# A change to a kernel

A Trainium2 kernel in raw Bass. Each change is traced through the code before it is run; then its result is given, and at the end why.

## The inputs

From the reference program:

~~~python
D_MODEL = 2048
BATCH = 1
SEQ = 256
DEPTH = 2
N_MIXERS = 4
HEAD_DIM = 128
N_HEADS = D_MODEL // HEAD_DIM
N_KV_HEADS = 4
GROUP = N_HEADS // N_KV_HEADS
INNER = N_HEADS * HEAD_DIM
KV_WIDTH = N_KV_HEADS * HEAD_DIM
IDX_HEADS = 16
IDX_DIM = 64
DSA_TOPK = 256
MOBA_BLOCK = 256
MOBA_TOPK = 3
RET_HEADS = 8
RET_QK_DIM = D_MODEL // RET_HEADS
RET_V_DIM = 2 * RET_QK_DIM
RET_INNER = RET_HEADS * RET_V_DIM
RET_CHUNK = 128
Q_BLOCK = 128
ROPE_THETA = 10000.0
EPS = 1e-6
NEG = -1e30
A_WIDTHS = (INNER, KV_WIDTH, KV_WIDTH, INNER, IDX_HEADS * IDX_DIM, IDX_DIM, IDX_HEADS)
B_WIDTHS = (INNER, KV_WIDTH, KV_WIDTH, INNER)
C_WIDTHS = (RET_HEADS * RET_QK_DIM, RET_HEADS * RET_QK_DIM, RET_INNER, RET_INNER)
D_WIDTHS = (INNER, INNER, INNER, INNER, N_HEADS)
DEPTH_2 = 1
NSA_HEADS = 8
NSA_KV_HEADS = 2
NSA_GROUP = NSA_HEADS // NSA_KV_HEADS
NSA_DIM = NSA_HEADS * HEAD_DIM
NSA_KV_DIM = NSA_KV_HEADS * HEAD_DIM
CMP_BLOCK = 32
CMP_STRIDE = 16
SEL_BLOCK = 64
SEL_TOPK = 16
def setup_inputs(seed=0):
    out = dict(first_inputs(seed))
    for name, value in second_inputs(seed + 1).items():
        if name != "x":
            out[name + "_2"] = value
    return out
def setup_inputs(seed=0):
    import zlib
    import numpy as np
    out = dict(_drawn_inputs(seed))
    spreads = {}
    factors = {'a_norm': 2.769,
     'a_q_norm': 8.0,
     'a_k_norm': 8.0,
     'b_norm': 8.0,
     'b_q_norm': 8.0,
     'b_k_norm': 8.0,
     'norm1_w_2': 17.15,
     'dn_norm_w_2': 60.224,
     'cmp_pe_k_2': 200.0,
     'cmp_pe_v_2': 200.0,
     'norm2_w_2': 31.648,
     'norm_f_w_2': 21.952,
     'cmp_w1_k_2': 14.158,
     'cmp_w2_k_2': 14.779,
     'cmp_w1_v_2': 4.279,
     'cmp_w2_v_2': 3.425}
    for name, (base, spread) in spreads.items():
        noise = np.random.default_rng([zlib.crc32(name.encode()), seed]).standard_normal(out[name].shape)
        drawn = base * np.exp(spread * noise) if base else spread * noise
        out[name] = __import__('jax').numpy.asarray(drawn.astype(out[name].dtype))
    for name, factor in factors.items():
        out[name] = (out[name] * factor).astype(out[name].dtype)
    return out
~~~

## The kernel

This version passes the check below. Parts that the changes do not touch are left out, as marked.

~~~python
# ... lines 1 to 5 stand in the diff
F32 = mybir.dt.float32
F32R = mybir.dt.float32r
ALU = mybir.AluOpType
ACT = mybir.ActivationFunctionType
AX = mybir.AxisListType
P = 128
T = 256
TB = T // P
D = 2048
CH = 512
QK = 4
HK = 2
NC_D = D // CH
# ... lines 19 to 21 left out
KEEP = min(256, T // 4)
EPS = 1e-6
NEG = -1e30
REMOVED = -3e38
N2 = 8
NC2 = (T - 32) // 16 + 1
DH = 8
# ... lines 29 to 34 stand in the diff
PADC = 32
INDEX_COL = 5120
Q_COL, KV_COL, GATE_COL = 0, N2 * HD, N2 * HD + 6 * 2 * HD
DN_COL = GATE_COL + 3 * N2
Z_COL = DN_COL + 3 * DH * HD
AB_COL = Z_COL + DH * HD
MERGE_COL = AB_COL + 2 * DH
# ... lines 42 to 87 left out
class Signals:
# ... lines 89 to 97 left out
    def did(self, name, *key, by=1):
        sem, line = self.sem(name), SEMAPHORE_OF.get(name, name)
        self.count[line] += by
        assert (name,) + key not in self.value, (name, key)
        self.value[(name,) + key] = self.count[line]
        return sem, by
    def at(self, name, *key):
        sem = self.sem(name)
        if self.told is None:
            return sem, 1
        return sem, self.told[(name,) + key]
Chunk = namedtuple("Chunk", "name first quads parts width row0 k0 xs fresh taker tiles")
def weight_plan():
    chunks, at = [], 0
    def add(name, parts, taker, quads=4, row0=0, k0=0, xs="X", fresh=None, tiles=QK):
        nonlocal at
        chunks.append(Chunk(name, at, quads, parts, sum(p[2] for p in parts), row0, k0, xs, fresh, taker, tiles))
# ... lines 115 to 158 left out
def side_plan(chunks):
    by = {c.name: c for c in chunks}
# ... lines 161 to 163 left out
    first = lambda n: 4 * by[n].first
    after = lambda n: 4 * (by[n].first + by[n].quads)
# ... lines 166 to 187 left out
    for before, l in (("a", "b"), ("b", "c"), ("c", "d")):
# ... lines 189 to 235 left out
def tiles_of(buffer, ch, half):
    mine = buffer[:, half * HK:(half + 1) * HK, :]
    if ch.tiles == QK:
        return mine[:, :, 0:ch.width]
    n = ch.tiles // 2
    return mine.rearrange("p k n -> p (k n)")[:, 0:n * ch.width].rearrange("p (k n) -> p k n", k=n)
def sides_of(tasks, starts, visit, live):
    for name, *args in starts.get(visit, ()):
        if name in tasks:
            live.append(tasks[name](*args))
    for g in list(live):
        if next(g, "over") == "over":
            live.remove(g)
def memory(nc, ctx):
    M = Names()
    sb = lambda name, shape, dt=F32: ctx.enter_context(nc.sbuf_tensor(name, shape, dt))[tuple(slice(0, n) for n in shape)]
    M.X = sb("X", [P, TB, D])
    XH, XL = sb("XH", [P, D // P, T], F32R), sb("XL", [P, D // P, T], F32R)
    M.W = [sb(f"W{i}", [P, QK, CH]) for i in range(4)]
    M.WH = [sb(f"WH{i}", [P, QK, CH], F32R) for i in range(2)]
    M.WL = [sb(f"WL{i}", [P, QK, CH], F32R) for i in range(2)]
    bank = lambda name: ctx.enter_context(nc.psum_tensor(name, [P, CH], F32))
    M.ACC = [bank(f"ACC{t}") for t in range(TB)]
    M.TP = [bank(f"TP{i}") for i in range(2)]
    M.banks = ctx.enter_context(nc.psum_tensor("SCPV", [P, 4, CH], F32))[:, :, :]
    M.SC, M.PV = [M.banks[:, i, :] for i in range(2)], [M.banks[:, 2 + i, :] for i in range(2)]
    M.consts = sb("consts", [P, CONST_COLS])
    c = lambda n: M.consts[:, CONST_AT[n][0]:CONST_AT[n][1]]
    by_block = lambda n: c(n).rearrange("p (t w) -> p t w", t=TB)
    M.ident, M.causal = c("identity"), c("causal")
    M.cos, M.sin, M.cos_i, M.sin_i = by_block("cos"), by_block("sin"), by_block("cos_index"), by_block("sin_index")
    M.gains = sb("gains", [P, 4, D // P])
    M.ss, M.rs = sb("sums_of_squares", [P, 5, NC_D, TB]), sb("reciprocal_roots", [P, 5, TB])
    M.sq8, M.NM, M.SUM = sb("head_squares", [P, 16]), sb("maxima", [P, GRP, TB]), sb("denominators", [P, GRP, TB])
    M.rq = [sb(f"query_roots{g}", [P, TB, GRP]) for g in range(2)]
    M.small = sb("small_tables", [P, 8, TB * DH])
    M.NAR = sb("narrow", [P, TB, NAR])
    M.dn_norms, roots = sb("delta_norms", [P, 2, 8]), sb("root_steps", [P, 116])
    M.root_of, M.root_room, n = {}, {}, 0
    for name, size in dict(norm=TB, keys=8, queries=8, dn0=8, dn1=8, dn_out=16).items():
        M.root_of[name], M.root_room[name], n = roots[:, n:n + size], roots[:, n + size:n + 2 * size], n + 2 * size
    early = ExitStack()
    A = early.enter_context(nc.sbuf_tensor("arena", [P, 22720], F32))
# ... lines 279 to 286 left out
    M.G = [cut(1024 * i, TB, CH) for i in range(2)]
    M.QI, M.QIT = cut(0, TB, IH * ID), cut(2048, IH // 2, T)
    M.K, M.KT, M.V, M.Q = cut(4096, TB, CH), cut(5120, NKV, T), cut(6144, TB, CH), cut(7168, TB, D)
    M.TM, M.SQ = cut(11264, 2 * CH), cut(12288, 2 * CH)
    own_att = lambda at: (cut(at, GRP, T), [cut(at + 1024 + 384 * i, 3 * P) for i in range(2)], [cut(at + 1792 + 384 * i, 3 * P) for i in range(2)],
                          [cut(at + 2560 + 384 * i, 3 * P) for i in range(2)])
    M.att = own_att(13312)
    M.REL, M.SCORE, M.MASK = [cut(16640 + 384 * i, 3 * P) for i in range(4)], cut(18176, 3 * P), cut(18560, 3 * P)
    M.NT = {"a.kw": cut(6144, T), "c.nar": cut(12288, T)}
    M.KW, M.KI, M.WI, M.KIT, M.TOP = cut(18944, TB, ID + IH), cut(21200, TB, 2, 2 * ID), cut(19360, TB, IH), cut(21712, 2, T), cut(19648, TB, 8)
    M.tables = cut(19664, 4, TB, HD)
    M.QKG = cut(20688, 2, 2, HD)
    M.YT = [cut(1024 * c, HQ, T) for c in range(3)]
    M.m4 = []
# ... lines 301 to 307 left out
        for n, at in dict(TB=room[11], PB=room[11] + 256, LB=room[16], MB=room[16] + 256, SB=room[10]).items():
            m[n] = cut(at, TB, HQ, BK)
        M.m4.append(m)
    M.dn_squares = cut(9216, TB, DH * HD)
    M.RAW = [cut(9216 + 1024 * c, TB, CH) for c in range(3)]
    M.KV = cut(12288, TB, 6 * 2 * HD)
    M.OD, M.ZG = cut(15360, TB, DH * HD), cut(17408, TB, DH * HD)
    dn = {}
    at = 19456
    for n, size in dict(ones=P, tri=P, lower=P, levels=2 * P, blocks=P, small=6 * BK, conv=24 * 4, dt=DH, alog=DH).items():
        dn[n], at = cut(at, size), at + size
    M.dn, M.dn_consts = dn, cut(19456, 6 * P + 6 * BK)
    M.TM3 = cut(20848, 1024)
    M.MG0, M.MG1 = cut(0, TB, D), cut(9216, TB, D)
    M.HT, M.quarters = [cut(i * HD, HD) for i in range(2)], cut(2 * HD, 2 * NC2)
    M.W1, M.BL = cut(4096, 32, HD), cut(8192, 32, PADC)
    M.att3 = own_att(4096)
    M.BD, M.CP, M.CPT = cut(7424, 2, HQ, HD), cut(8448, TB, P), cut(8704, TB, P)
    M.Q2, M.KC = cut(9216, TB, N2 * HD), cut(11264, 4, T)
    M.ON = cut(17408, TB, N2 * HD)
    M.KS, M.KCT, M.GV4 = cut(19456, 4, T), cut(20480, 2 * PADC), cut(20544, 2 * P)
    M.CW, M.MC, M.NG = cut(21872, 2, HD + 32), cut(22192, TB * HQ * PADC + HQ + TB), cut(22454, HD)
    M.H1, M.GB = [cut(22582 + 30 * j, 2 * NC2) for j in range(2)], cut(22642, 3, TB, N2)
    M.GBS, M.CS = cut(22690, TB, HQ), cut(22698, TB * HQ)
    early.close()
    SG, H = [sb(f"SG{i}", [P, TB, CH]) for i in range(2)], [sb(f"H{i}", [P, TB, CH]) for i in range(2)]
# ... lines 334 to 339 stand in the diff
    nc, M, a, at, did = K.nc, K.M, K.a, K.at, K.did
    sp = nc.sync
    for ch in K.chunks:
        for q in range(ch.quads):
            n = ch.first + q
            if n < NC_D:
                cs = slice(n * CH, (n + 1) * CH)
                sp.dma_start(M.X[:, :, cs], a["x"][0, :, cs].rearrange("(t p) d -> p t d", p=P)).then_inc(*did(f"x_landed{n}", by=16))
            if n >= 4:
                sp.wait_ge(*at("weights_rest", n - 4, 1))
            row = ch.row0 + q * QK * P
            place = 0
            for w, col, width in ch.parts:
                src = a[w][0][row:row + ch.tiles * P, col:col + width].rearrange("(k p) n -> p k n", p=P)
                if ch.tiles != QK:
                    for half in range(2):
                        ks = slice(half * ch.tiles // 2, (half + 1) * ch.tiles // 2)
# ... lines 357 to 369 stand in the diff
    TP, SC, PV, ident = M.TP, M.SC, M.PV, M.ident
    emptied = {}
    def wait_empty(bank):
        if bank in emptied:
            pe.wait_ge(*at(*emptied[bank]))
    def turn(key, c):
        src, ready = K.turned[key]
        if ready(c):
            pe.wait_ge(*at(*ready(c)))
        for j in range(2):
            wait_empty(f"TP{j}")
            for k in range(2):
                for t in range(TB):
                    col = (2 * j + k) * P
                    ins = TR(TP[j][:, (2 * k + t) * P:(2 * k + t + 1) * P], src(c)[:, t, col:col + P], ident)
# ... lines 385 to 387 left out
    def keys(l):
        for _ in range(8):
# ... lines 390 to 409 left out
    def heads_attended(l, g, QT, PT, kt, vt):
        for i in range(GRP + 2):
            if i < GRP:
                b = i % 2
                wait_empty(f"SC{b}")
                MM(SC[b][:, 0:P], QT[:, i, 0:P], kt(0, P), start=True, stop=True)
                MM(SC[b][:, P:3 * P], QT[:, i, P:T], kt(0, T), start=True, stop=True).then_inc(*did("scores_multiplied", l, g, i))
# ... lines 417 to 426 left out
            if i >= 2:
# ... lines 428 to 433 left out
                MM(PV[b][:, HD:2 * HD], PT[b][:, 2 * P:3 * P], vt(1), start=False, stop=True).then_inc(*did("outputs_multiplied", l, g, h))
# ... lines 435 to 439 left out
        return (M.att if l in "ab" else M.att3)[2]
# ... lines 441 to 448 left out
    def index():
# ... lines 450 to 468 left out
        for h in range(IH):
# ... lines 470 to 473 left out
            MM(banks[b][:, P:3 * P], M.QIT[:, h // 2, P:T], M.KIT[:, h % 2, :], start=True, stop=True).then_inc(*did("index_scored", h))
            emptied[name] = ("index_taken", h)
            yield
    def dn_gates():
        for _ in range(5):
# ... lines 479 to 483 left out
        MM(TP[0][:, TB * DH:2 * TB * DH], M.dn["ones"], G, start=True, stop=True).then_inc(*did("dn_summed"))
# ... lines 485 to 497 left out
    def dn_norms(i, s):
        sc, pv, ones = SC[s], PV[s], M.dn["ones"]
        for _ in range(3):
            yield
        wait_empty(f"SC{s}")
# ... lines 503 to 508 left out
        for _ in range(5):
# ... lines 510 to 512 left out
        MM(pv[:, :], ones, K.dn_sq(s, 1), start=True, stop=True).then_inc(*did("dn_norm_rows", i, s))
        emptied[f"PV{s}"] = ("dn_normed", i, s)
        yield
    def dn(i):
# ... lines 517 to 520 left out
        part = lambda n: slice(BK * n, BK * (n + 1))
# ... lines 522 to 656 left out
    def compress(j):
        for _ in range(4):
            yield
        wait_empty(f"SC{j}")
# ... lines 661 to 675 left out
        MM(TP[j][:, 0:2 * NC2], M.HT[j], M.quarters, start=True, stop=True).then_inc(*did("hidden_summed", j))
# ... lines 677 to 702 left out
    def nsa_attend(g):
# ... lines 704 to 710 left out
        for t in range(TB):
            for h in range(HQ):
                c = (t * HQ + h) * PADC
                ins = MM(SC[0][:, c:c + PADC], QT[:, h, t * P:(t + 1) * P], M.KCT[:, g * PADC:(g + 1) * PADC], start=True, stop=True)
        ins.then_inc(*did("compressed_scored", g))
        emptied["SC0"] = ("compressed_masked", g)
        for _ in range(6):
# ... lines 718 to 720 left out
        for t in range(TB):
            ins = TR(TP[0][:, t * P:(t + 1) * P], M.CP[:, t, :], ident)
# ... lines 723 to 727 left out
        for t in range(TB):
            wait_empty(f"PV{t}")
            MM(PV[t][:, :], M.CPT[:, t, :], M.BD[:, g, :, :].rearrange("p h d -> p (h d)"), start=True, stop=True).then_inc(*did("compressed_outputs", g, t))
            emptied[f"PV{t}"] = ("compressed_stored", g, t)
        yield
        for b in (1, 2):
            kind = (3, 5)[b - 1]
            yield from heads_attended("c", (g, b), QT, PT, lambda t0, n: M.KS[:, 2 * (b - 1) + g, t0:t0 + n],
                                      lambda t: M.KV[:, t, kind * 2 * HD + g * HD:kind * 2 * HD + (g + 1) * HD])
# ... lines 737 to 744 stand in the diff
        w = K.width_of[name]
        pe.wait_ge(*at("acc_taken_act", name, 0))
        wait_empty("TP0")
        for t in range(TB):
            ins = TR(TP[0][:, t * w:(t + 1) * w], M.NT[name][0:w, t * P:(t + 1) * P], ident[0:w, 0:w])
        ins.then_inc(*did("narrow_transposed", name))
        emptied["TP0"] = ("narrow_taken", name)
        yield
    tasks["narrow"], tasks["second_turn"] = narrow, second_turn
    live, visit, taken = [], 0, [None] * TB
    for ch in K.chunks:
        hi, lo = M.hi[ch.xs], M.lo[ch.xs]
        if ch.tiles != QK:
            n, out = ch.first, M.ACC[0][0:ch.width, 0:T]
            pe.wait_ge(*at(*taken[0], 0))
# ... lines 760 to 766 stand in the diff
                    MM(out, WH[:, j, :], lo[:, k, :], start=False, stop=False)
                    ins = MM(out, WL[:, j, :], hi[:, k, :], start=False, stop=k == ch.tiles - 1)
                ins.then_inc(*did("multiplied", n, part // 2, part % 2))
                sides_of(tasks, K.starts, visit, live)
# ... lines 771 to 779 stand in the diff
                    pe.wait_ge(*at("turned", ch.fresh, 2 * q + half))
                for t in range(TB):
                    if q == 0 and half == 0 and taken[t]:
                        pe.wait_ge(*at(*taken[t], t))
                    out = M.ACC[t][:, 0:ch.width]
                    for k in range(half * HK, (half + 1) * HK):
                        x = ch.k0 + q * QK + k
                        hx, lx = hi[:, x, t * P:(t + 1) * P], lo[:, x, t * P:(t + 1) * P]
                        MM(out, hx, WH[:, k, 0:ch.width], start=q == 0 and k == 0, stop=False)
                        MM(out, hx, WL[:, k, 0:ch.width], start=False, stop=False)
                        ins = MM(out, lx, WH[:, k, 0:ch.width], start=False, stop=last and k == QK - 1)
                    ins.then_inc(*did("multiplied", n, half, t))
                    sides_of(tasks, K.starts, visit, live)
                    visit += 1
        taken = [("acc_taken_" + ch.taker, ch.name)] * TB
    assert not live
def act_program(K):
    nc, M, a, at, did = K.nc, K.M, K.a, K.at, K.did
    act = nc.scalar
    held = [None]
    def A(out, in_, func, **how):
        if func in (ACT.Exp, ACT.Ln):
            if held[0] != "log_exp":
                act.preload_act_table_set("natural_log_exp_and_others")
            held[0] = "log_exp"
        elif func in (ACT.Silu, ACT.Sigmoid, ACT.Gelu_apprx_tanh):
            held[0] = func
        return nc.scalar.activation(out, in_, func, **how)
    TP, SC, PV = M.TP, M.SC, M.PV
    rsx = {"a": 0, "b": 1, "c": 2, "d": 3}
    scale_of = lambda l, t: M.rs[:, rsx[l], t:t + 1]
    def turn(key, c):
        gain, hi, k0 = K.gain_of(key), M.hi[K.xs_of(key)], K.k0_of(key)
        for j in range(2):
            k = k0 + 4 * c + 2 * j
            act.wait_ge(*at("transposed", key, 2 * c + j))
            if gain is None:
                A(hi[:, k:k + 2, :].rearrange("p k t -> p (k t)"), TP[j][:, :], ACT.Copy).then_inc(*did("turned_hi", key, 2 * c + j))
            else:
                A(hi[:, k, :], TP[j][:, 0:T], ACT.Copy, scale=gain[:, k:k + 1])
                A(hi[:, k + 1, :], TP[j][:, T:2 * T], ACT.Copy, scale=gain[:, k + 1:k + 2]).then_inc(*did("turned_hi", key, 2 * c + j))
            yield
    def squares(l, c):
        i = "abcdf".index(l)
        if l == "f" and c == 0:
            act.preload_act_table_set("natural_log_exp_and_others")
            held[0] = "log_exp"
        if c:
            act.wait_ge(*at("squares_summed", l, c - 1))
        for t in range(TB):
            if l == "a":
                act.wait_ge(*at(f"x_landed{c}"))
            else:
                act.wait_ge(*at("acc_taken_dve", {"b": "a.o", "c": "b.o", "d": "c.o", "f": "d.p2c"}[l] + str(c), t))
            ins = A(M.SQ[:, t * CH:(t + 1) * CH] if l in "abc" else K.square_room[:, t, :], M.X[:, t, c * CH:(c + 1) * CH], ACT.Square, accum_out=M.ss[:, i, c, t:t + 1])
        ins.then_inc(*did("squares_summed", l, c))
        yield
    def roots(l):
        i = "abcdf".index(l)
        act.wait_ge(*at("mean_squares", l))
        A(M.rs[:, i, :], M.root_of["norm"], ACT.Ln).then_inc(*did("log_mean_squares", l))
        act.wait_ge(*at("log_mean_squares", l))
        A(M.rs[:, i, :], M.rs[:, i, :], ACT.Exp, scale=-0.5).then_inc(*did("root_estimates", l))
        yield
    def keys(l):
        act.wait_ge(*at("acc_taken_act", l + ".k", 1))
        A(M.SQ, M.K.rearrange("p t w -> p (t w)"), ACT.Square).then_inc(*did("keys_squared", l))
# ... lines 847 to 849 left out
        A(M.sq8[:, 0:8], M.root_of["keys"], ACT.Ln).then_inc(*did("key_logs", l))
        act.wait_ge(*at("key_logs", l))
        A(M.sq8[:, 0:8], M.sq8[:, 0:8], ACT.Exp, scale=-0.5).then_inc(*did("key_root_estimates", l))
        for _ in range(7):
            yield
        for j in range(2):
            act.wait_ge(*at("keys_transposed", l, j))
            A(M.KT[:, 2 * j:2 * j + 2, :].rearrange("p h t -> p (h t)"), TP[j][:, :], ACT.Copy).then_inc(*did("keys_turned", l, j))
            yield
    def queries(l, g):
        act.wait_ge(*at("acc_taken_act", f"{l}.q{g}", 1))
        A(M.SQ.rearrange("p (t w) -> p t w", t=TB), M.Q[:, :, g * CH:(g + 1) * CH], ACT.Square).then_inc(*did("queries_squared", l, g))
# ... lines 862 to 865 left out
        A(rq, M.root_of["queries"], ACT.Ln).then_inc(*did("query_logs", l, g))
        act.wait_ge(*at("query_logs", l, g))
        A(rq, rq, ACT.Exp, scale=-0.5).then_inc(*did("query_root_estimates", l, g))
        yield
    def queries_turned(l, g, QT):
        yield
        for j in range(2):
            act.wait_ge(*at("queries_transposed", l, g, j))
            A(QT[:, 2 * j:2 * j + 2, :].rearrange("p h t -> p (h t)"), TP[j][:, :], ACT.Copy).then_inc(*did("queries_turned", l, g, j))
            yield
    def heads_attended(l, g, att, store=None):
        QT, LG, PR, PT = att
        for i in range(GRP + 2):
            yield
            if 1 <= i <= GRP:
                h = i - 1
                act.wait_ge(*at("probs_transposed", l, g, h))
                A(PT[h % 2], TP[h % 2][:, 0:3 * P], ACT.Copy).then_inc(*did("probs_turned", l, g, h))
# ... lines 884 to 886 left out
            if i < GRP:
# ... lines 888 to 890 left out
                A(PR[b][:, P:3 * P], LG[b][:, P:3 * P], ACT.Exp, bias=M.NM[:, i, 1:2], accum_out=M.SUM[:, i, 1:2]).then_inc(*did("probs_exponentiated", l, g, i))
            yield
    def attend(l, g):
        yield from queries_turned(l, g, M.att[0])
        def store(h):
# ... lines 896 to 899 left out
            A(M.Q[:, 1, c:c + HD], PV[h % 2][:, HD:2 * HD], ACT.Copy, scale=M.SUM[:, h, 1:2]).then_inc(*did("outputs_taken", l, g, h))
        yield from heads_attended(l, g, M.att, store)
    def index():
        for j in range(IH // 4):
            act.wait_ge(*at("index_transposed", j))
            A(M.QIT[:, 2 * j:2 * j + 2, :].rearrange("p j t -> p (j t)"), TP[j % 2][:, :], ACT.Copy).then_inc(*did("index_turned", j))
            yield
        act.wait_ge(*at("index_transposed", 4))
        A(M.KIT.rearrange("p n t -> p (n t)"), TP[0][:, :], ACT.Copy).then_inc(*did("index_turned", 4))
        yield
        banks = SC + PV
        for h in range(IH):
# ... lines 912 to 914 left out
            A(M.REL[h % 4], banks[h % 4][:, 0:3 * P], ACT.Relu, scale=ID ** -0.5).then_inc(*did("index_taken", h))
            yield
    def dn_gates():
# ... lines 918 to 924 left out
        A(E1, E1, ACT.Exp, scale=-1.0).then_inc(*did("dn_rates_exp"))
# ... lines 926 to 930 left out
        nc.scalar.activation(E1, E1, ACT.Ln, bias=1.0).then_inc(*did("dn_rates_log"))
# ... lines 932 to 950 left out
        for _ in range(3):
# ... lines 952 to 961 left out
        for _ in range(3):
# ... lines 963 to 967 left out
        A(norms, norms, ACT.Exp, scale=-0.5).then_inc(*did("dn_norm_estimates", i, s))
        yield
    def dn(i):
        m, banks = M.m4[i], M.banks
        part = lambda n: slice(BK * n, BK * (n + 1))
# ... lines 973 to 1035 left out
    def dn_out():
        for i in range(2):
            act.wait_ge(*at("dn_outputs_taken", i, 1))
        A(K.dn_out_room, M.OD, ACT.Square).then_inc(*did("dn_out_squared"))
# ... lines 1040 to 1043 left out
        A(M.sq8, M.root_of["dn_out"], ACT.Ln).then_inc(*did("dn_out_logs"))
        act.wait_ge(*at("dn_out_logs"))
        A(M.sq8, M.sq8, ACT.Exp, scale=-0.5).then_inc(*did("dn_out_roots"))
        yield
    def compress_turn():
        yield
        for n in range(2):
            act.wait_ge(*at("compress_transposed", n))
            A(M.KC[:, 2 * n:2 * n + 2, :].rearrange("p h t -> p (h t)"), TP[n][:, :], ACT.Copy).then_inc(*did("compress_turned", n))
            yield
    def compress(j):
        for _ in range(6):
            yield
        act.wait_ge(*at("hidden_multiplied", j))
        A(M.HT[j], SC[j][:, 0:HD], ACT.Copy).then_inc(*did("hidden_taken", j))
# ... lines 1059 to 1064 left out
    def nsa_keys():
        yield
        for j in range(2):
            act.wait_ge(*at("nsa_keys_transposed", j))
            A(M.KS[:, 2 * j:2 * j + 2, :].rearrange("p h t -> p (h t)"), TP[j][:, :], ACT.Copy).then_inc(*did("nsa_keys_turned", j))
            yield
    def nsa_attend(g):
# ... lines 1072 to 1075 left out
        A(M.CP, M.CP, ACT.Exp).then_inc(*did("compressed_exponentiated", g))
        for _ in range(5):
            yield
        act.wait_ge(*at("compressed_transposed", g))
        A(M.CPT.rearrange("p t n -> p (t n)"), TP[0][:, 0:T], ACT.Copy).then_inc(*did("compressed_turned", g))
        yield
        yield
        for t in range(TB):
            act.wait_ge(*at("compressed_outputs", g, t))
            A(M.ON[:, t, g * CH:(g + 1) * CH], PV[t][:, :], ACT.Copy).then_inc(*did("compressed_stored", g, t))
# ... lines 1086 to 1094 left out
    def narrow(name):
        w, to = K.width_of[name], {"a.kw": M.KW, "c.nar": M.NAR}[name]
        yield
        act.wait_ge(*at("reciprocal_roots", name[0]))
# ... lines 1099 to 1103 left out
    def take(ch, t):
        l, name = ch.name[0], ch.name[2:]
        if ch.tiles != QK:
            if t == 1:
                act.wait_ge(*at("multiplied", ch.first, 1, 1))
                A(M.NT[ch.name][0:ch.width, :], M.ACC[0][0:ch.width, 0:T], ACT.Copy).then_inc(*did("acc_taken_act", ch.name, 0))
# ... lines 1110 to 1120 left out
        elif name.startswith("mg"):
            i = int(name[2])
            out, f = (M.MG0, M.MG1)[i // 4][:, t, (i % 4) * CH:(i % 4 + 1) * CH], ACT.Copy
        elif l == "c" and name[0] in "qkv":
            out, f = M.RAW["qkv".index(name[0])][:, t, :], ACT.Copy
        elif name[0] == "z":
            i = int(name[1])
            out, f = M.ZG[:, t, i * CH:(i + 1) * CH], ACT.Silu
        elif l == "d":
            out, f = M.SG[int(name[1:]) % 2][:, t, :], ACT.Silu
        elif name == "k":
            out, f = M.K[:, t, :], ACT.Copy
        elif name == "v":
            out, f = M.V[:, t, :], ACT.Copy
        elif name[0] == "q":
            g = int(name[1])
            out, f = M.Q[:, t, g * CH:(g + 1) * CH], ACT.Copy
        else:
            out, f = M.G[int(name[1]) % 2][:, t, :], ACT.Silu
        if t == 0:
            act.wait_ge(*at("reciprocal_roots", l))
            if K.room_of(ch.name):
                act.wait_ge(*at(*K.room_of(ch.name)))
        act.wait_ge(*at("multiplied", ch.first + ch.quads - 1, 1, t))
# ... lines 1145 to 1155 stand in the diff
    act.dma_start(M.gains[:, :, :], a["norm_gains"]).then_inc(*did("gains_landed", by=16))
    act.preload_act_table_set("natural_log_exp_and_others")
    held[0] = "log_exp"
    act.wait_ge(*at("gains_landed"))
    for n in range(2):
        for half, _ in enumerate(turn("x.a", n)):
            round_up(n, half)
    act.dma_start(M.consts[:, P:], a["consts"][:, P:]).then_inc(*did("consts_landed", by=16))
    act.dma_start(M.QKG.rearrange("p l n w -> p (l n w)"), a["qk_gains"].partition_broadcast(P)).then_inc(*did("qk_gains_landed", by=16))
    live, visit = [], 0
    for ch in K.chunks:
        for q in range(ch.quads):
            n = ch.first + q
            for half in range(2):
                for t in range(TB):
                    if q == ch.quads - 1 and half == 1 and ch.taker == "act":
                        take(ch, t)
                    sides_of(tasks, K.starts, visit, live)
                    visit += 1
# ... lines 1175 to 1191 stand in the diff
    TP, SC, PV = M.TP, M.SC, M.PV
    heads = lambda ap: ap.rearrange("p t (h w) -> p t h w", w=HD)
    def turn(key, c):
        gain, hi, lo, k0 = K.gain_of(key), M.hi[K.xs_of(key)], M.lo[K.xs_of(key)], K.k0_of(key)
        for j in range(2):
            k = k0 + 4 * c + 2 * j
            dve.wait_ge(*at("turned_hi", key, 2 * c + j))
            if gain is None:
                two = lambda x: x[:, k:k + 2, :].rearrange("p k t -> p (k t)")
                TT(two(lo), TP[j][:, :], two(hi).bitcast(F32), ALU.subtract).then_inc(*did("turned", key, 2 * c + j))
            else:
                STT(lo[:, k, :], TP[j][:, 0:T], gain[:, k:k + 1], hi[:, k, :].bitcast(F32), ALU.mult, ALU.subtract)
                STT(lo[:, k + 1, :], TP[j][:, T:2 * T], gain[:, k + 1:k + 2], hi[:, k + 1, :].bitcast(F32), ALU.mult, ALU.subtract).then_inc(*did("turned", key, 2 * c + j))
            yield
    def roots(l):
        i = "abcdf".index(l)
        for c in range(NC_D):
            dve.wait_ge(*at("squares_summed", l, c))
        sums, room = M.root_of["norm"], M.root_room["norm"]
        V.tensor_reduce(sums, M.ss[:, i].rearrange("p c t -> p t c"), AX.X, ALU.add).then_inc(*did("square_totals", l))
        dve.wait_ge(*at("square_totals", l))
        TS(sums, sums, 1.0 / D, EPS, ALU.mult, ALU.add).then_inc(*did("mean_squares", l))
        dve.wait_ge(*at("root_estimates", l))
        refine(sums, M.rs[:, i, :], room, "norm", l).then_inc(*did("reciprocal_roots", l))
        yield
# ... lines 1217 to 1229 left out
    def refine(x, y, room, *key):
        TT(room, y, y, ALU.mult).then_inc(*did("refined", 0, *key))
        dve.wait_ge(*at("refined", 0, *key))
        STT(room, room, -0.5, x, ALU.mult, ALU.mult).then_inc(*did("refined", 1, *key))
        dve.wait_ge(*at("refined", 1, *key))
        return STT(y, room, 1.5, y, ALU.add, ALU.mult)
# ... lines 1236 to 1248 left out
    def keys(l):
        yield
        dve.wait_ge(*at("keys_squared", l))
        sums, room = M.root_of["keys"], M.root_room["keys"]
        V.tensor_reduce(sums, M.SQ.rearrange("p (n w) -> p n w", w=HD), AX.X, ALU.add).then_inc(*did("key_square_sums", l))
        dve.wait_ge(*at("key_square_sums", l))
        TS(sums, sums, 1.0 / HD, EPS, ALU.mult, ALU.add).then_inc(*did("key_squares", l))
# ... lines 1256 to 1258 left out
        refine(sums, M.sq8[:, 0:8], room, "keys", l).then_inc(*did("key_roots", l))
# ... lines 1260 to 1267 left out
    def queries(l, g):
# ... lines 1269 to 1271 left out
        sums, room = M.root_of["queries"], M.root_room["queries"]
        V.tensor_reduce(sums, M.SQ.rearrange("p (n w) -> p n w", w=HD), AX.X, ALU.add).then_inc(*did("query_square_sums", l, g))
        dve.wait_ge(*at("query_square_sums", l, g))
        TS(sums, sums, HD * EPS, None, ALU.add).then_inc(*did("query_squares", l, g))
# ... lines 1276 to 1278 left out
        refine(sums, rq, room, "queries", l, g).then_inc(*did("query_roots", l, g))
        yield from rotate(heads(M.Q[:, :, g * CH:(g + 1) * CH]), M.tables[:, 0], M.tables[:, 1], GRP, HD, M.TM, ("queries", l, g))
        yield
    def heads_attended(l, g, att, mask, root, store):
        QT, LG, PR, PT = att
        for i in range(GRP + 2):
            yield
            if i < GRP:
# ... lines 1287 to 1291 left out
                STT(LG[b][:, P:3 * P], SC[b][:, P:3 * P], root(1, i), mask[:, P:3 * P], ALU.mult, ALU.add).then_inc(*did("scores_masked", l, g, i))
                dve.wait_ge(*at("scores_masked", l, g, i))
                V.tensor_reduce(M.NM[:, i, 0:1], LG[b][:, 0:P], AX.X, ALU.max, negate=True)
                V.tensor_reduce(M.NM[:, i, 1:2], LG[b][:, P:3 * P], AX.X, ALU.max, negate=True).then_inc(*did("scores_topped", l, g, i))
# ... lines 1296 to 1299 left out
            if i < GRP:
                dve.wait_ge(*at("probs_exponentiated", l, g, i))
                V.reciprocal(M.SUM[:, i, :], M.SUM[:, i, :]).then_inc(*did("denominators_inverted", l, g, i))
# ... lines 1303 to 1320 left out
    def index():
        dve.wait_ge(*at("narrow_taken", "a.kw"))
        dve.wait_ge(*at("index_rotated", 1))
        for _ in rotate(by_head(M.KW[:, :, 0:ID], 1), M.cos_i, M.sin_i, 1, ID, M.TM, ("index", 2)):
# ... lines 1325 to 1329 left out
        TS(M.WI, M.KW[:, :, ID:ID + IH], IH ** -0.5, None, ALU.mult).then_inc(*did("index_keys_roped"))
        for _ in range(IH // 4 + 1):
# ... lines 1332 to 1365 left out
    def dn_gates():
        by = lambda ap: ap.rearrange("p (t h) -> p t h", t=TB)
# ... lines 1368 to 1372 left out
        for _ in range(3):
# ... lines 1374 to 1380 left out
        for _ in range(4):
# ... lines 1382 to 1415 left out
    def dn_norms(i, s):
        sc, pv, y = SC[s], PV[s], M.YT[1][:, s * PH:(s + 1) * PH, :].rearrange("p h w -> p (h w)")
        sums, norms = M.root_of[f"dn{s}"], M.dn_norms[:, s, :]
        n = PH * TB
        for _ in range(4):
# ... lines 1421 to 1431 left out
        for _ in range(3):
# ... lines 1433 to 1436 left out
    def dn(i):
# ... lines 1438 to 1533 left out
        V.tensor_copy(m["STATE"], heads(PV[0][:, :])).then_inc(*did("dn_state", i))
# ... lines 1535 to 1540 left out
    def dn_out():
# ... lines 1542 to 1545 left out
        sums, room = M.root_of["dn_out"], M.root_room["dn_out"]
        V.tensor_reduce(sums, K.dn_out_room.rearrange("p t (h w) -> p (t h) w", w=HD), AX.X, ALU.add).then_inc(*did("dn_out_sums"))
        dve.wait_ge(*at("dn_out_sums"))
        TS(sums, sums, 1.0 / HD, EPS, ALU.mult, ALU.add).then_inc(*did("dn_out_squares"))
# ... lines 1550 to 1553 left out
        refine(sums, M.sq8, room, "dn_out").then_inc(*did("dn_out_inverse"))
# ... lines 1555 to 1570 left out
    def compress(j):
        dve.wait_ge(*at("compress_turned", 1))
        dve.wait_ge(*at("compress_weights_landed"))
        if j == 0:
            V.memset(M.BL[:, :, 2 * NC2:PADC], 0.0)
            V.tensor_reduce(M.quarters, M.ident.rearrange("p (j c) -> p c j", j=4)[:, 0:2 * NC2, :], AX.X, ALU.add).then_inc(*did("quarters_stacked"))
# ... lines 1577 to 1586 left out
    def compressed():
        V.memset(M.KCT, 0.0)
        V.memset(M.GV4, 0.0).then_inc(*did("hidden_cleared"))
# ... lines 1590 to 1596 left out
        for _ in range(3):
# ... lines 1598 to 1611 left out
    def nsa_attend(g):
        for _ in range(4):
# ... lines 1614 to 1619 left out
        STT(M.CP, SC[0][:, 0:TB * HQ * PADC].rearrange("p (t n) -> p t n", t=TB), HD ** -0.5, cmp_mask, ALU.mult, ALU.add).then_inc(*did("compressed_masked", g))
        dve.wait_ge(*at("compressed_masked", g))
        V.tensor_reduce(M.CS, cp, AX.X, ALU.max).then_inc(*did("compressed_maxima", g))
        dve.wait_ge(*at("compressed_maxima", g))
        TT(cp, cp, wide, ALU.subtract).then_inc(*did("compressed_topped", g))
# ... lines 1625 to 1627 left out
        V.tensor_reduce(M.CS, cp, AX.X, ALU.add).then_inc(*did("compressed_sums", g))
        dve.wait_ge(*at("compressed_sums", g))
        V.reciprocal(M.CS, M.CS).then_inc(*did("compressed_inverse", g))
# ... lines 1631 to 1636 left out
        for _ in range(6):
            yield
        scale = K.constant_root
# ... lines 1640 to 1654 left out
    def mixed(c):
        cs = slice(c * CH, (c + 1) * CH)
        dve.wait_ge(*at("acc_taken_dve", f"c.ud{c}", 1))
        TT(M.MG0[:, :, cs], M.MG0[:, :, cs], M.MG1[:, :, cs], ALU.add).then_inc(*did("mixed", c))
        yield
    def gained(c):
        dve.wait_ge(*at("final_gain_landed"))
        dve.wait_ge(*at("squares_summed", "f", c))
        x = M.X[:, :, c * CH:(c + 1) * CH]
        TT(x, x, M.NF[:, c * CH:(c + 1) * CH].unsqueeze(1).to_broadcast([P, TB, CH]), ALU.mult).then_inc(*did("gained", c))
        yield
    def take(ch, t):
        l, name = ch.name[0], ch.name[2:]
        acc = M.ACC[t][:, 0:ch.width]
# ... lines 1669 to 1674 left out
        dve.wait_ge(*at("multiplied", ch.first + ch.quads - 1, 1, t))
        if name[0] == "u" and l == "d":
            j = int(name[1:]) % 2
            ins = STT(M.H[j][:, t, :], acc, M.rs[:, 3, t:t + 1], M.SG[j][:, t, :], ALU.mult, ALU.mult)
        elif name[0] == "u":
            g = (M.MG0 if name[1] == "n" else M.MG1)[:, t, int(name[2]) * CH:(int(name[2]) + 1) * CH]
            ins = TT(g, acc, g, ALU.mult)
        else:
            c = int(name[-1])
            x = M.X[:, t, c * CH:(c + 1) * CH]
            ins = TT(x, acc, x, ALU.add)
        ins.then_inc(*did("acc_taken_dve", ch.name, t))
# ... lines 1687 to 1693 stand in the diff
    dve.wait_ge(*at("gains_landed"))
    for n in range(2):
        for half, _ in enumerate(turn("x.a", n)):
            rest(n, half)
    live, visit, owed = [], 0, None
    for ch in K.chunks:
        for q in range(ch.quads):
            n = ch.first + q
            for half in range(2):
# ... lines 1703 to 1722 stand in the diff
    pool.wait_ge(*at("tables_made", "b"))
    pool.wait_ge(*at("queries_roped", "b", NKV - 1))
    n = 0
    pool.dma_start(M.dn_consts, a["dn_consts"]).then_inc(*did("dn_consts_landed", 0, by=16))
    pool.dma_start(M.dn["conv"], a["dn_conv"]).then_inc(*did("dn_consts_landed", 1, by=16))
    pool.dma_start(M.dn["dt"], a["dt_bias_2"][0].partition_broadcast(P)).then_inc(*did("dn_consts_landed", 2, by=16))
    pool.dma_start(M.dn["alog"], a["a_log_2"][0].partition_broadcast(P)).then_inc(*did("dn_consts_landed", by=16))
    for j, kind in enumerate("kv"):
        pool.dma_start(M.CW[:, j, 0:HD], a[f"cmp_w2_{kind}_2"][0]).then_inc(*did("compress_weights_landed", kind, 0, by=16))
        pool.dma_start(M.CW[:, j, HD:], a[f"cmp_pe_{kind}_2"]).then_inc(*did("compress_weights_landed", kind, 1, by=16))
    pool.dma_start(M.NG, a["dn_norm_w_2"][0].partition_broadcast(P)).then_inc(*did("compress_weights_landed", "n", by=16))
    pool.dma_start(M.MC, a["cmp_masks"]).then_inc(*did("compress_weights_landed", by=16))
    pool.wait_ge(*at("dn_outputs_taken", 1, 1))
    pool.dma_start(M.W1, a["cmp_w1_k_2"][0].rearrange("(i d) e -> d i e", d=HD)).then_inc(*did("hidden_weights_landed0", by=16))
    pool.wait_ge(*at("hidden_multiplied", 0))
    pool.dma_start(M.W1, a["cmp_w1_v_2"][0].rearrange("(i d) e -> d i e", d=HD)).then_inc(*did("hidden_weights_landed1", by=16))
    pool.wait_ge(*at("turned", "x.d", 7))
    pool.dma_start(M.NF, a["norm_f_w_2"].partition_broadcast(P)).then_inc(*did("final_gain_landed", by=16))
def program(nc, a, out, told):
    with ExitStack() as ctx:
        S = Signals(nc, ctx, told)
        M = memory(nc, ctx)
        K = Names()
        K.nc, K.M, K.a, K.out, K.at, K.did = nc, M, a, out, S.at, S.did
        K.chunks = weight_plan()
# ... lines 1748 to 1753 stand in the diff
        K.dn_sq = lambda s, c: M.TM3[:, s * CH:(s + 1) * CH] if c == 0 else (M.m4[0]["VB"][1], M.m4[0]["KD"])[s].rearrange("p h w -> p (h w)")
        wide = lambda x: lambda c: x[:, :, c * CH:(c + 1) * CH]
        K.turned = {"x.a": (wide(M.X), lambda c: (f"x_landed{c}",)),
                    "x.b": (wide(M.X), lambda c: ("acc_taken_dve", f"a.o{c}", 1)),
                    "x.c": (wide(M.X), lambda c: ("acc_taken_dve", f"b.o{c}", 1)),
                    "x.d": (wide(M.X), lambda c: ("acc_taken_dve", f"c.o{c}", 1)),
# ... lines 1760 to 1765 left out
        for p, n in enumerate(FF_PARTS):
            K.turned[f"h{p}.d"] = (lambda c, done=done: M.H[(done + c) % 2], lambda c, done=done: ("acc_taken_dve", f"d.u{done + c}", 1))
            done += n
        K.gain_of = lambda key: M.gains[:, "abcd".index(key[2]), :] if key[0] == "x" else None
        K.xs_of = lambda key: "H" if key[0] == "h" else "X"
        K.k0_of = lambda key: 8 if key == "od.c" else 0
        K.rotated = lambda key: {"keys": ("keys_roped",), "queries": ("queries_roped",), "index": ("index_rotated",), "nsa": ("nsa_roped",),
                                 "nsa_queries": ("nsa_queries_roped",)}[key[0]] + key[1:]
        K.constant_root = HD ** -0.5
        K.room_of = room_of
# ... lines 1776 to 1815 left out
    for _ in range(2):
# ... lines 1817 to 1822 left out
~~~

## The check

Each version is built for the chip and then run in the instruction-level simulator with its race detector on. The run must end, and the outputs must be finite and agree with the reference within bounds. A version can fail by a data race, a semaphore race, a deadlock, NaN or inf, wrong values, a read of memory that it has not written, or a refusal by the build. The simulator fills memory that was never written with NaN and refuses most reads of bytes that still belong to an earlier tile.

## Change 1, to the kernel above

~~~diff
--- before.py
+++ after.py
@@ -1,5 +1,6 @@
 from collections import namedtuple
 from contextlib import ExitStack
+import itertools
 import numpy as np
 import concourse.bass as bass
 from concourse import mybir
@@ -29,6 +30,7 @@
 PH = 2
 F_FF = 5632
 FF_PARTS = (4, 4, 3)
+WARM = (10, 22)
 HQ = 4
 LEVELS = 7
 BK, BLOCK_LEVELS = 32, 5
@@ -334,6 +336,8 @@
     M.SG, M.H = SG, H
     HH, HL = sb("HH", [P, D // P, T], F32R), sb("HL", [P, D // P, T], F32R)
     M.NF = sb("final_gain", [P, D])
+    M.WH.append(sb("WH2", [P, QK, CH], F32R))
+    M.WL.append(sb("WL2", [P, QK, CH], F32R))
     M.hi, M.lo = {"X": XH, "H": HH}, {"X": XL, "H": HL}
     return M
 def sp_program(K):
@@ -357,13 +361,19 @@
                         sp.dma_start(tiles_of(M.W[n % 4], ch, half)[:, :, place:place + width], src[:, ks, :]).then_inc(*did(f"weights_landed{n % 4}", n, place, half, by=16))
                     place += width
                     continue
+                if n == 0:
+                    for half in range(2):
+                        ks = slice(half * HK, (half + 1) * HK)
+                        sp.dma_start(M.W[0][:, ks, :], src[:, ks, :]).then_inc(*did("weights_landed0", 0, 0, half, by=16))
+                    continue
                 sp.dma_start(M.W[n % 4][:, :, place:place + width], src).then_inc(*did(f"weights_landed{n % 4}", n, place, by=16))
                 place += width
     for t in range(TB):
-        sp.wait_ge(*at("normalised", t))
-        sp.dma_start(K.out[0, t * P:(t + 1) * P, 2 * CH:], M.X[:, t, 2 * CH:]).then_inc(*did("x_stored", t, by=16))
-    sp.wait_ge(*at("x_stored", TB - 1))
-    sp.wait_ge(*at("x_stored_left", TB - 1))
+        for by, c in (("normalised", 2), ("normalised_left", 0), ("normalised", 3), ("normalised_left", 1)):
+            sp.wait_ge(*at(by, t, c))
+            cs = slice(c * CH, (c + 1) * CH)
+            sp.dma_start(K.out[0, t * P:(t + 1) * P, cs], M.X[:, t, cs]).then_inc(*did("x_stored", t, c, by=16))
+    sp.wait_ge(*at("x_stored", TB - 1, 1))
 def pe_program(K):
     nc, M, at, did = K.nc, K.M, K.at, K.did
     pe, MM, TR = nc.tensor, nc.tensor.matmul, nc.tensor.transpose
@@ -737,8 +747,12 @@
     tasks = dict(turn=turn, keys=keys, attend=attend, index=index, dn_gates=dn_gates, dn_conv=dn_conv, dn_norms=dn_norms, dn=dn,
                  compress_turn=compress_turn, compress=compress, nsa_keys=nsa_keys, compressed=compressed, nsa_attend=nsa_attend)
     pe.wait_ge(*at("identity_landed"))
+    for n in range(WARM[0]):
+        TR(SC[n % 2][:, 0:P], ident, ident)
     for _ in turn("x.a", 0):
         pass
+    for n in range(WARM[1]):
+        TR(SC[n % 2][:, 0:P], ident, ident)
     def second_turn():
         yield from turn("x.a", 1)
     def narrow(name):
@@ -760,7 +774,7 @@
             for part in range(4):
                 if part % 2 == 0:
                     pe.wait_ge(*at("weights_rest", n, part // 2))
-                WH, WL = tiles_of(M.WH[n % 2], ch, part // 2), tiles_of(M.WL[n % 2], ch, part // 2)
+                WH, WL = tiles_of(M.WH[K.pair(n)], ch, part // 2), tiles_of(M.WL[K.pair(n)], ch, part // 2)
                 for k in range(part * ch.tiles // 4, (part + 1) * ch.tiles // 4):
                     j = k % (ch.tiles // 2)
                     MM(out, WH[:, j, :], hi[:, k, :], start=k == 0, stop=False)
@@ -771,9 +785,28 @@
                 visit += 1
             taken[0] = ("acc_taken_act", ch.name)
             continue
+        if ch is K.chunks[-1]:
+            for t in range(TB):
+                for q, half in itertools.product(range(ch.quads), range(QK // HK)):
+                    n = ch.first + q
+                    WH, WL = M.WH[K.pair(n)], M.WL[K.pair(n)]
+                    if t == 0:
+                        pe.wait_ge(*at("weights_rest", n, half))
+                    if q == 0 and half == 0:
+                        pe.wait_ge(*at(*taken[t], t))
+                    for k in range(half * HK, (half + 1) * HK):
+                        x = q * QK + k
+                        hx, lx, final = hi[:, x, t * P:(t + 1) * P], lo[:, x, t * P:(t + 1) * P], x == ch.quads * QK - 1
+                        MM(M.ACC[t][:, :], hx, WH[:, k, :], start=x == 0, stop=False)
+                        MM(M.ACC[t][:, :], hx, WL[:, k, :], start=False, stop=False)
+                        ins = MM(M.ACC[t][:, :], lx, WH[:, k, :], start=False, stop=final)
+                    ins.then_inc(*did("multiplied", n, half, t))
+                    sides_of(tasks, K.starts, visit, live)
+                    visit += 1
+            continue
         for q in range(ch.quads):
             n, last = ch.first + q, q == ch.quads - 1
-            WH, WL = M.WH[n % 2], M.WL[n % 2]
+            WH, WL = M.WH[K.pair(n)], M.WL[K.pair(n)]
             for half in range(QK // HK):
                 pe.wait_ge(*at("weights_rest", n, half))
                 if ch.fresh:
@@ -1145,11 +1178,13 @@
         A(out, acc, f, scale=s).then_inc(*did("acc_taken_act", ch.name, t))
     def round_up(n, half):
         ch = K.chunk_of[n]
-        if half == 0:
+        if n == 0:
+            act.wait_ge(*at("weights_landed0", 0, 0, half))
+        elif half == 0:
             act.wait_ge(*at(f"weights_landed{n % 4}", n, ch.width - ch.parts[-1][2], *(() if ch.tiles == QK else (1,))))
-        if n >= 2:
+        if 2 <= n < K.n_quads - 1:
             act.wait_ge(*at("multiplied", n - 2, half, 1))
-        A(tiles_of(M.WH[n % 2], ch, half), tiles_of(M.W[n % 4], ch, half), ACT.Copy).then_inc(*did("weights_rounded", n, half))
+        A(tiles_of(M.WH[K.pair(n)], ch, half), tiles_of(M.W[n % 4], ch, half), ACT.Copy).then_inc(*did("weights_rounded", n, half))
     tasks = dict(turn=turn, merge_gates=merge_gates, narrow=narrow, squares=squares, roots=roots, keys=keys, queries=queries, attend=attend, index=index, dn_gates=dn_gates, dn_conv=dn_conv,
                  dn_norms=dn_norms, dn=dn, dn_out=dn_out, compress_turn=compress_turn, compress=compress, nsa_keys=nsa_keys, nsa_attend=nsa_attend)
     act.dma_start(M.ident, a["consts"][:, 0:P]).then_inc(*did("identity_landed", by=16))
@@ -1175,17 +1210,19 @@
                 if n + 2 < K.n_quads:
                     round_up(n + 2, half)
     assert not live
-    for _ in squares("f", NC_D - 1):
-        pass
-    for _ in roots("f"):
-        pass
-    act.wait_ge(*at("gained", 1))
-    act.wait_ge(*at("reciprocal_roots", "f"))
     for t in range(TB):
-        x = M.X[:, t, 0:2 * CH]
-        A(x, x, ACT.Copy, scale=M.rs[:, 4, t:t + 1]).then_inc(*did("normalised_left", t))
-        act.wait_ge(*at("normalised_left", t))
-        act.dma_start(K.out[0, t * P:(t + 1) * P, 0:2 * CH], x).then_inc(*did("x_stored_left", t, by=16))
+        act.wait_ge(*at("acc_taken_dve", f"d.p2c{NC_D - 1}", t))
+        A(K.square_room[:, t, :], M.X[:, t, (NC_D - 1) * CH:], ACT.Square, accum_out=M.ss[:, 4, NC_D - 1, t:t + 1]).then_inc(*did("last_squares", t))
+        root = M.rs[:, 4, t:t + 1]
+        act.wait_ge(*at("mean_squares", "f", t))
+        A(root, M.root_of["norm"][:, t:t + 1], ACT.Ln).then_inc(*did("log_mean_squares", "f", t))
+        act.wait_ge(*at("log_mean_squares", "f", t))
+        A(root, root, ACT.Exp, scale=-0.5).then_inc(*did("root_estimates", "f", t))
+        act.wait_ge(*at("gained", 1))
+        act.wait_ge(*at("reciprocal_roots", "f", t))
+        for c in range(2):
+            x = M.X[:, t, c * CH:(c + 1) * CH]
+            A(x, x, ACT.Copy, scale=root).then_inc(*did("normalised_left", t, c))
 def dve_program(K):
     nc, M, at, did = K.nc, K.M, K.at, K.did
     dve, V, TT, TS, STT = nc.vector, nc.vector, nc.vector.tensor_tensor, nc.vector.tensor_scalar, nc.vector.scalar_tensor_tensor
@@ -1687,7 +1724,22 @@
     def rest(n, half):
         ch = K.chunk_of[n]
         dve.wait_ge(*at("weights_rounded", n, half))
-        TT(tiles_of(M.WL[n % 2], ch, half), tiles_of(M.W[n % 4], ch, half), tiles_of(M.WH[n % 2], ch, half).bitcast(F32), ALU.subtract).then_inc(*did("weights_rest", n, half))
+        TT(tiles_of(M.WL[K.pair(n)], ch, half), tiles_of(M.W[n % 4], ch, half), tiles_of(M.WH[K.pair(n)], ch, half).bitcast(F32), ALU.subtract).then_inc(*did("weights_rest", n, half))
+    def final(t):
+        sums, root = M.root_of["norm"][:, t:t + 1], M.rs[:, 4, t:t + 1]
+        for c in range(NC_D - 1):
+            dve.wait_ge(*at("squares_summed", "f", c))
+        dve.wait_ge(*at("last_squares", t))
+        V.tensor_reduce(sums, M.ss[:, 4, :, t], AX.X, ALU.add).then_inc(*did("square_totals", "f", t))
+        dve.wait_ge(*at("square_totals", "f", t))
+        TS(sums, sums, 1.0 / D, EPS, ALU.mult, ALU.add).then_inc(*did("mean_squares", "f", t))
+        dve.wait_ge(*at("root_estimates", "f", t))
+        refine(sums, root, M.root_room["norm"][:, t:t + 1], "norm", "f", t).then_inc(*did("reciprocal_roots", "f", t))
+        dve.wait_ge(*at("gained", 2))
+        dve.wait_ge(*at("reciprocal_roots", "f", t))
+        x, y = (M.X[:, t, c * CH:(c + 1) * CH] for c in (2, 3))
+        TS(x, x, root, None, ALU.mult).then_inc(*did("normalised", t, 2))
+        STT(y, y, root, M.NF[:, 3 * CH:], ALU.mult, ALU.mult).then_inc(*did("normalised", t, 3))
     tasks = dict(turn=turn, roots=roots, tables=tables, keys=keys, queries=queries, attend=attend, gate=gate, index_rope=index_rope, index=index,
                  dn_gates=dn_gates, dn_conv=dn_conv, dn_norms=dn_norms, dn=dn, dn_out=dn_out, nsa_rope=nsa_rope, compress=compress, compressed=compressed,
                  nsa_queries=nsa_queries, nsa_attend=nsa_attend, mixed=mixed, gained=gained)
@@ -1703,20 +1755,14 @@
                 for t in range(TB):
                     if q == ch.quads - 1 and half == 1 and ch.taker == "dve":
                         take(ch, t)
+                        if ch is K.chunks[-1]:
+                            final(t)
                     sides_of(tasks, K.starts, visit, live)
                     visit += 1
                     if t == 0 and owed:
                         rest(*owed)
                 owed = (n + 2, half) if n + 2 < K.n_quads else None
     assert not live
-    for _ in roots("f"):
-        pass
-    dve.wait_ge(*at("gained", 2))
-    dve.wait_ge(*at("reciprocal_roots", "f"))
-    for t in range(TB):
-        x, y = (M.X[:, t, c * CH:(c + 1) * CH] for c in (2, 3))
-        STT(y, y, M.rs[:, 4, t:t + 1], M.NF[:, 3 * CH:], ALU.mult, ALU.mult)
-        TS(x, x, M.rs[:, 4, t:t + 1], None, ALU.mult).then_inc(*did("normalised", t))
 def pool_program(K):
     nc, M, a, at, did = K.nc, K.M, K.a, K.at, K.did
     pool = nc.gpsimd
@@ -1748,6 +1794,7 @@
         K.starts = side_plan(K.chunks)
         K.chunk_of = {c.first + q: c for c in K.chunks for q in range(c.quads)}
         K.n_quads = len(K.chunk_of)
+        K.pair = lambda n: 2 if n == K.n_quads - 1 else n % 2
         K.width_of = {c.name: c.width for c in K.chunks}
         K.square_room = M.SG[1]
         K.dn_out_room = M.dn_squares
~~~

### Trace

1. Inventory, in diff order.
- `itertools` is imported and `WARM = (10, 22)` is added.
- `memory`: WH2 and WL2, 8192 B per partition each, are allocated after `early.close()`.
- SP: quad 0 is loaded as two DMAs into `M.W[0]`, both on `weights_landed0`. Output stores go to SP per (t, c), all on `x_stored`.
- PE: transposes of `ident` into SC[0] and SC[1] come before and after `turn("x.a", 0)`. Pairs are chosen by `K.pair`, and the last chunk runs t outermost.
- ACT: `round_up` waits per half for n == 0, and skips `multiplied` for the last quad. The tail is per t: `last_squares`, Ln, Exp, `normalised_left`.
- DVE: `rest` uses `K.pair`, `final(t)` is called inside the loop, and the old tail is removed.
- `K.pair` returns 2 for the last quad, otherwise n % 2.

2. Space and overlay. After the arena closes, SG takes 8192 B, H 8192, HH 16384, HL 16384 and NF 8192, which makes 57344. WH2 and WL2 bring it to 73728, below the arena's 22720 * 4 = 90880. The peak therefore does not grow. If placed in order, they cover columns 14336 to 18432, over part of KV, OD, part of ZG and part of ON, among others. These four are layer c data. The only writer of pair 2 is `round_up(L)` and `rest(L)` for the last quad L. It runs at the end of layer d, after ACT waited for `multiplied` of quad L-3, which PE reaches only through `x.d` turned from the finished `c.o` sums. No stale reader is left.

3. Warm-up transposes. `TR(SC[n % 2][:, 0:P], ident, ident)` follows `pe.wait_ge(*at("identity_landed"))`, so its input is present. The output is a 128-column fp32 transpose in PSUM. Nothing reads SC before a later `start=True` matmul or transpose. Later writers are PE as well, and the Trainium skill states that matmuls start and complete in program order. No other engine touches those banks this early.

4. Last chunk on PE. Could t outermost deadlock? A four-quad chunk would: `round_up(L-1)` waits `multiplied` (L-3, half, 1), which would follow the t = 0 use of L-1. `FF_PARTS = (4, 4, 3)` and the name `d.p2c3` point to three quads, L-2, L-1 and L; the plan line is left out. Their pairs are two alternating ones plus pair 2. `round_up(L-2)` waits on L-4 and `round_up(L-1)` on L-3, both in the preceding chunk. Quad L waits on nothing and overwrites no earlier pair. All three stay resident for t = 1. For t = 0, x runs 0 to 11, start is at x == 0 and stop at 11; t = 1 repeats this in ACC1. Visits are 2 * 3 * 2 = 12, unchanged.

5. Can DVE supply `weights_rest` of L before it blocks in `final(0)`? `owed = (n + 2, half)` at n = L-2, half 1 gives (L, 1), performed at L-1, half 0, t = 0. `final(0)` comes at L, half 1. All rests come earlier, so PE is not starved.

6. `final(t)` data. `take(ch, t)` writes X chunk 3. ACT waits `acc_taken_dve` for that t, squares it and signals `last_squares`; DVE waits for that, which orders both the read-after-write and the overwrite of chunk 3. `sums` is [P,1] and `M.ss[:, 4, :, t]` is [P,4] over X. The chain `square_totals`, `mean_squares`, `log_mean_squares`, `root_estimates`, `refined` has a wait at each link, and the keys carry t. The last `reciprocal_roots` is waited before `root` is used as a scalar.

7. `dve.wait_ge(*at("gained", 2))` now sits inside the loop. If `gained(2)` were planned later than visit 9 of the chunk, DVE would wait for itself. The plan line is left out, so nothing rests on it. If it precedes, DVE has seen `squares_summed` f 2 before `acc_taken_dve`, which also orders ACT's reuse of `square_room`. The removed `squares("f", 3)` wait is thereby covered.

8. ACT tail and stores. Chunks 0 and 1 wait for `gained` 1 and the root of t, then signal `normalised_left` per c. SP waits for each (t, c) before its store. Eight stores share `x_stored`; the only wait is for the last, 8 * 16 = 128, the full total. Partial counts cannot meet it.

9. Quad 0 load. SP issues, with no wait between them:
`sp.dma_start(M.W[0][:, ks, :], src[:, ks, :]).then_inc(*did("weights_landed0", 0, 0, half, by=16))`
for half 0 and half 1. `did` takes the semaphore from `name` alone; `half` is only part of the dictionary key. Recorded values are 16 for half 0 and 32 for half 1. The shape [P,2,512] fits if quad 0 is one full-width part; that plan line is left out.

10. Who waits? `if n == 0: act.wait_ge(*at("weights_landed0", 0, 0, half))`. At half 0 ACT waits for >= 16 while both DMAs may be in flight. Is 16 proof that half 0 landed? The Trainium skill says that a DMA's 16 is the sum of up to 16 engine completions, that completion is not FIFO per issuing engine, and that two in-flight DMAs sharing a semaphore can fill each other's count. For example, 10 increments from half 0 and 6 from half 1 reach 16 with tiles 0 and 1 of W0 incomplete.

11. Does another line order them? ACT first waits `gains_landed` and `transposed` through `turn("x.a", 0)`, which depend on `x_landed0`, the gains and the identity, not on W0. SP's next wait is at n = 4. Nothing separates half 1's increments from the half 0 wait. The printed older form waited only on the last key: for two-half loads, `(1,)` under `half == 0`, the full total. Here that total is waited only at half 1. The later reuse for n = 4 is behind `weights_rest` (0, 1), so it adds no confusion.

12. Ranking. The first fault met is the half 0 wait on `weights_landed0`, at the start of the kernel and present on every schedule as an ambiguous wait: 16 can be met by different increments. An early pass would also let `A(...WH[0]...)` read unlanded bytes, but the wait itself is the root. The position of `gained(2)` is a lesser, unseen risk. The forecast is a semaphore race on `weights_landed0`.

Verdict before the run: it fails with a semaphore race (chance of passing: 14 in 100).

### Result

The version failed with a semaphore race.

~~~text
SemaphoreRace: Activation (I-13242) waits for semaphore $101 weights_landed0 >= 16, which can be met by SP (I-50) (incremented it to 16) and also by SP (I-51) (incremented it to 32): on hardware the wait may pass after either.
~~~

## Trying a fix

Steps 9 to 11 hold the fault: I-50 and I-51 are the half 0 and half 1 loads of quad 0, raising `weights_landed0` ($101) to 16 and 32, and I-13242 is the `round_up(0, 0)` wait for 16. Half 0 needs a semaphore that no concurrent load raises.

~~~diff
--- before.py
+++ after.py
@@ -365,5 +365,5 @@
                     for half in range(2):
                         ks = slice(half * HK, (half + 1) * HK)
-                        sp.dma_start(M.W[0][:, ks, :], src[:, ks, :]).then_inc(*did("weights_landed0", 0, 0, half, by=16))
+                        sp.dma_start(M.W[0][:, ks, :], src[:, ks, :]).then_inc(*did(("first_half_landed", "weights_landed0")[half], 0, 0, half, by=16))
                     continue
                 sp.dma_start(M.W[n % 4][:, :, place:place + width], src).then_inc(*did(f"weights_landed{n % 4}", n, place, by=16))
@@ -1180,5 +1180,5 @@
         ch = K.chunk_of[n]
         if n == 0:
-            act.wait_ge(*at("weights_landed0", 0, 0, half))
+            act.wait_ge(*at(("first_half_landed", "weights_landed0")[half], 0, 0, half))
         elif half == 0:
             act.wait_ge(*at(f"weights_landed{n % 4}", n, ch.width - ch.parts[-1][2], *(() if ch.tiles == QK else (1,))))
~~~

Each half now meets its own wait at 16. The next increment of `weights_landed0`, for quad 4, follows `weights_rest` (0, 1) and so the half 1 wait. Both halves stay in flight together. The patch costs one semaphore, likely made on demand like `last_squares`. The main remaining risk is the left-out position of `gained(2)` against `final(0)`, which could deadlock or leave `square_room` unordered. A pass is more likely than not. Chance of passing: 77 in 100.

The patched version passed the check.

The pass confirms the two-name split in the simulator; it was not run on a chip. The patch cures the fault: each wait for 16 has one source. It keeps both halves in flight, gives up only one semaphore, and no other printed place needs mending. The forecast guessed that `gained(2)`, in a left-out plan line, might deadlock or leave `square_room` unordered; the pass shows neither.

## Why change 1 failed

The deciding rule is in the message, and the Trainium skill's DMA page gives the hardware reason: each DMA's 16 is collected from engines that finish independently, so two DMAs in flight on one semaphore can fill each other's count. Before the change a single DMA loaded quad 0.

On a chip the early pass could let ACT round bytes of `M.W[0]` that have not landed. How often it would happen here: not run.

The trace in hindsight. Steps 9 to 11 decided it and hold.

Recounted: 73728 B against the 90880 B arena, 12 visits, and 8 stores giving 128 all hold.

Step 4 inferred the three quads from `FF_PARTS`, and steps 7 and 9 left the place of `gained(2)` and the shape of quad 0 to unprinted plan lines. The pass of the patched version, which keeps all of that code, settles these for the simulator: no deadlock from t outermost or from `gained(2)`, and the quad 0 load fits. The pair 2 overlay and the warm-up transposes pass there too.

To carry over. When one load is split into several DMAs with a wait per part, check that each part has its own semaphore, or that the next part is issued only after the earlier part has landed; a key that differs only in a dictionary separates nothing.
